# A change to a kernel

A Trainium2 kernel in raw Bass. Each change is traced through the code before it is run; then its result is given, and at the end why.

## The inputs

From the reference program:

~~~python
D_MODEL = 1024
BATCH = 1
SEQ = 512
DEPTH = 2
N_A_LAYERS = DEPTH // 2
N_B_LAYERS = DEPTH - N_A_LAYERS
NORM_EPS = 1e-6
RWKV_HEAD = 64
RWKV_HEADS = D_MODEL // RWKV_HEAD
DECAY_LORA = max(32, int(round(1.8 * (D_MODEL ** 0.5) / 32)) * 32)
AAA_LORA = max(32, int(round(1.8 * (D_MODEL ** 0.5) / 32)) * 32)
GATE_LORA = max(32, int(round(0.6 * (D_MODEL ** 0.8) / 32)) * 32)
GN_EPS = RWKV_HEAD * 1e-5
N_SHIFT_MIX = 6
DIL_PATTERNS = ((128, 1), (512, 4), (2048, 16))
N_DIL_GROUPS = len(DIL_PATTERNS)
DIL_HEADS = 8
DIL_HEAD_DIM = 64
Q_WIDTH = N_DIL_GROUPS * DIL_HEADS * DIL_HEAD_DIM
ATTN_OUT_WIDTH = DIL_HEADS * DIL_HEAD_DIM
N_EXPERT_GROUPS = 4
EXPERTS_PER_GROUP = 4
N_EXPERTS = N_EXPERT_GROUPS * EXPERTS_PER_GROUP
TOP_K_INNER = 2
EXPERT_HIDDEN = D_MODEL // 2
kernel_name = "yoco_rwkv7_dilated_hmoe"
~~~

The reference program's inputs, by name, type and shape:

~~~text
x: float32 [1, 512, 1024]
norm_mix_g: float32 [2, 1024]
norm_ffn_g: float32 [2, 1024]
rwkv_mu: float32 [1, 6, 1024]
rwkv_w_r: float32 [1, 1024, 1024]
rwkv_w_k: float32 [1, 1024, 1024]
rwkv_w_v: float32 [1, 1024, 1024]
rwkv_w0: float32 [1, 1024]
rwkv_w1: float32 [1, 1024, 64]
rwkv_w2: float32 [1, 64, 1024]
rwkv_a0: float32 [1, 1024]
rwkv_a1: float32 [1, 1024, 64]
rwkv_a2: float32 [1, 64, 1024]
rwkv_g1: float32 [1, 1024, 160]
rwkv_g2: float32 [1, 160, 1024]
rwkv_k_k: float32 [1, 1024]
rwkv_k_a: float32 [1, 1024]
rwkv_r_k: float32 [1, 16, 64]
rwkv_ln_w: float32 [1, 1024]
rwkv_ln_b: float32 [1, 1024]
rwkv_w_o: float32 [1, 1024, 1024]
kv_norm_g: float32 [1024]
w_kv: float32 [1024, 3072]
attn_w_q: float32 [1, 1024, 1536]
attn_w_o: float32 [1, 512, 1024]
moe_w_grp: float32 [2, 1024, 4]
moe_b_grp: float32 [2, 4]
moe_w_exp: float32 [2, 1024, 16]
moe_b_exp: float32 [2, 16]
moe_w_gate: float32 [2, 16, 1024, 512]
moe_w_up: float32 [2, 16, 1024, 512]
moe_w_down: float32 [2, 16, 512, 1024]
final_norm_g: float32 [1024]
~~~

## The kernel

This version passes the check below. Parts that the changes do not touch are left out, as marked.

~~~python
import concourse.bass as bass
from concourse import mybir
from contextlib import ExitStack
fp32 = mybir.dt.float32
i32 = mybir.dt.int32
fp32r = mybir.dt.float32r
ALU = mybir.AluOpType
ACT = mybir.ActivationFunctionType
AX = mybir.AxisListType
P = 128
T = 512
D = 1024
J = T // P
KT = D // P
HD = 64
H = D // HD
LORA = 64
GLORA = 160
C = 64
NC = T // C
# ... lines 21 to 27 left out
        self.eng, self.sem, self.base, self.n = eng, sem, 0, 0
# ... lines 29 to 32 left out
    def wait(self):
        self.eng.wait_ge(self.sem, self.base + self.n)
# ... lines 35 to 38 left out
        self.before, self.per = self.base + self.n, per
# ... lines 40 to 56 left out
    def sb(self, name, shape, dt=fp32):
        return self.enter_context(self.nc.sbuf_tensor(self.stage + name, shape, dt))
    def ps(self, name, shape, dt=fp32):
        return self.enter_context(self.nc.psum_tensor(self.stage + name, shape, dt))
    def sem(self, name):
        self.sems.append(self.nc.alloc_semaphore(self.stage + name))
        return self.sems[-1]
def rwkv_project(nc, io, g, rw):
    with Scope(nc, "project") as s:
# ... lines 66 to 75 left out
        ss = s.sb("ss", [P, J])
        rstd = s.sb("rstd", [P, J])
        r, k, w, a = rw["r"], rw["k"], rw["w"], rw["a"]
        flat = lambda t: t[:, :, :].rearrange("p a b -> p (a b)")
# ... lines 80 to 91 left out
        bank = g["bank"]
# ... lines 93 to 132 left out
                nc.vector.scalar_tensor_tensor(out=xtemp[:, kt % 2, :], in0=xx[:, kt, :], scalar=g["par"][:, mu + kt:mu + kt + 1],
                                               in1=xT[:, kt, 1:T + 1], op0=ALU.mult, op1=ALU.add).then_inc(temp_ok, 1)
# ... lines 135 to 265 left out
        def move(eng, who, name, i, u):
            b = bank[u % 8]
            eng.wait_ge(unit, u + 1)
# ... lines 269 to 275 left out
            if name == "w":
                if i == 1:
                    eng.wait_ge(g_stored, 16 * J)
                return nc.scalar.activation(w[:, i - 1, :], b[:, :], ACT.Sigmoid, bias=g["par"][:, W0 + i - 1:W0 + i])
            if name == "a":
                if i == 1:
                    eng.wait_ge(v_stored, 16 * J)
# ... lines 283 to 293 left out
        def _(act):
            act.wait_ge(x_in, 16)
            for j in range(J):
                nc.scalar.activation(xx[:, 0:2, :].rearrange("p a b -> p (a b)"), xtok[:, j, :], ACT.Square, accum_out=ss[:, j:j + 1]).then_inc(sumsq, 1)
                act.wait_ge(sumsq, j + 1)
            nc.scalar.activation(ss[:, :], ss[:, :], ACT.Sqrt, scale=1.0 / D, bias=g["eps"][:, 0:1]).then_inc(rms, 1)
            act.wait_ge(par_ok, 1)
            for kt in range(0, KT, 2):
                act.wait_ge(tr, kt + 1)
                nc.scalar.activation(xT[:, kt, 1:T + 1], bank[kt][:, :], ACT.Copy, scale=g["par"][:, GMIX + kt:GMIX + kt + 1]).then_inc(ev_t, 1)
# ... lines 304 to 329 left out
        def _(dve):
            dve.wait_ge(par_tr, 1)
            nc.vector.tensor_copy(g["par"][:, :], bank[7][:, 0:P]).then_inc(par_ok, 1)
            nc.vector.memset(xT[:, :, 0:1], 0.0).then_inc(zero_ok, 1)
            dve.wait_ge(rms, 1)
            nc.vector.reciprocal(rstd[:, :], ss[:, :]).then_inc(rstd_ok, 1)
# ... lines 336 to 339 left out
            for kt in range(1, KT, 2):
                dve.wait_ge(tr, kt + 1)
                nc.vector.tensor_scalar(xT[:, kt, 1:T + 1], bank[kt][:, :], g["par"][:, GMIX + kt:GMIX + kt + 1], None, ALU.mult).then_inc(ev_t, 1)
# ... lines 343 to 349 left out
            def mix(name, free):
                if free:
                    dve.wait_ge(unit, free)
                at = MU + KT * dict(order)[name]
                for kt in range(KT):
                    nc.vector.scalar_tensor_tensor(out=xm[:, kt, :], in0=xx[:, kt, :], scalar=g["par"][:, at + kt:at + kt + 1],
                                                   in1=xT[:, kt, 1:T + 1], op0=ALU.mult, op1=ALU.add).then_inc(mixed, 1)
# ... lines 357 to 378 left out
def rwkv_operands(nc, io, g, rw):
    with Scope(nc, "operands") as s:
        r, k, w, a, n, e1, e2, tmp = (rw[x] for x in ["r", "k", "w", "a", "n", "e1", "e2", "tmp"])
# ... lines 382 to 386 left out
        bank = g["bank"]
# ... lines 388 to 391 left out
        def _(dve):
            ch = Chain(dve, order)
            par = g["par"]
# ... lines 395 to 397 left out
            nc.vector.tensor_scalar(omk[:, :], par[:, KA_:KA_ + KT], -1.0, 1.0, ALU.mult, ALU.add).then_inc(small, 1)
            for i in range(2):
                nc.vector.tensor_scalar(hsel[:, :, i], par[:, RK_:RK_ + KT], g["blockones"][:, HD * i:HD * i + 1], None, ALU.mult).then_inc(small, 1)
            for m in range(KT):
                nc.vector.tensor_scalar(n[:, m, :], k[:, m, :], par[:, KK_ + m:KK_ + m + 1], None, ALU.mult).then_inc(n_ok, 1)
            ch.wait()
            for m in range(KT):
                nc.vector.tensor_tensor_scan(e1[:, m, :], reset[:, :], w[:, m, :], 0.0, ALU.mult, ALU.add).then_inc(cs_ok, 1)
# ... lines 406 to 420 left out
            nc.vector.tensor_copy(g["bonus"][:, :, :], bank[0][:, 0:J * H].rearrange("p (j h) -> p j h", j=J))
            dve.wait_ge(exp_ok, 3)
            for i in range(2):
                nc.vector.tensor_copy(rw["pc"][:, :, KT * i:KT * i + KT].rearrange("p c m -> p m c"), e1[HD * i:HD * i + HD, :, C - 1:T:C])
        @block.gpsimd
        def _(pool):
            ch = Chain(pool, pool_order)
            for m, pattern, per_partition in ((of_head[:, :, :], [[P, KT], [-HD, H]], 1), (to_head[:, :, :], [[P, KT], [1, P]], -HD)):
                ch.link(nc.gpsimd.memset(m, 1.0))
                ch.link(nc.gpsimd.affine_select(out=m, in_=m, compare_op=ALU.is_ge, fill=0.0, base=0, pattern=pattern, channel_multiplier=per_partition))
                nc.gpsimd.affine_select(out=m, in_=m, compare_op=ALU.is_ge, fill=0.0, base=HD - 1, pattern=[[-a, b] for a, b in pattern],
                                        channel_multiplier=-per_partition).then_inc(sel_ok, 1)
            for m in range(KT):
                pool.wait_ge(cs_ok, m + 1)
                nc.gpsimd.tensor_tensor(w[:, m, :], e1[:, m, :], w[:, m, :], ALU.subtract).then_inc(ex_ok, 1)
# ... lines 436 to 443 left out
        def _(act):
            par = g["par"]
            for m in range(KT):
                nc.scalar.activation(tmp[:, m, :], k[:, m, :], ACT.Square, scale=par[:, KK_ + m:KK_ + m + 1]).then_inc(sq_ok, 1)
            act.wait_ge(sum_ok, 1)
            nc.scalar.activation(norms[:, :], bank[0][0:H, :], ACT.Sqrt).then_inc(root_ok, 1)
            act.wait_ge(small, 3)
            for m in range(KT):
                nc.scalar.activation(tmp[:, m, :], a[:, m, :], ACT.Identity, scale=par[:, KA_ + m:KA_ + m + 1], bias=omk[:, m:m + 1]).then_inc(rate_ok, 1)
# ... lines 453 to 455 left out
            nc.scalar.activation(e2[:, :, :], e1[:, :, :], ACT.Exp, scale=-DECAY).then_inc(exp_ok, 1)
            act.wait_ge(exp_ok, 2)
            nc.scalar.activation(e1[:, :, :], e1[:, :, :], ACT.Exp, scale=DECAY).then_inc(exp_ok, 1)
        @block.tensor
        def _(pe):
            pe.wait_ge(sel_ok, 2)
            for m in range(KT):
                pe.wait_ge(sq_ok, m + 1)
                last = nc.tensor.matmul(bank[0][0:H, :], of_head[:, m, :], tmp[:, m, :], start=m == 0, stop=m == KT - 1)
            last.then_inc(sum_ok, 1)
            pe.wait_ge(rcp_ok, 1)
            for m in range(KT):
                nc.tensor.matmul(bank[m][:, :], to_head[:, m, :], norms[:, :], start=True, stop=True).then_inc(spread_ok, 1)
            pe.wait_ge(small, 3)
            pe.wait_ge(nn_ok, 1)
            for m in range(KT):
                pe.wait_ge(rk_ok, m + 1)
                for j in range(J):
                    last = nc.tensor.matmul(bank[0][:, H * j + 2 * m:H * j + 2 * m + 2], tmp[:, m, j:T:J], hsel[:, m, :], start=True, stop=True)
            last.then_inc(bonus_mm, 1)
def rwkv_chunks(nc, io, g, rw):
    PAIRS, GP = H // 2, 4
    with Scope(nc, "chunks") as s:
        r, k, w, a, n, e1, e2, tmp = (rw[x] for x in ["r", "k", "w", "a", "n", "e1", "e2", "tmp"])
        tf = tmp[:, :, :].rearrange("p a b -> p (a b)")
# ... lines 481 to 574 stand in the diff
                    src = bank[6 + b][:, :].rearrange("p (m r k) -> p m r k", m=GP, r=2)
# ... lines 576 to 598 stand in the diff
                for gr in range(2):
                    wait("fe_done", 2, gr + 1)
# ... lines 601 to 637 stand in the diff
                        nc.vector.tensor_tensor(be[half(q // 2), pairs(q % 2), 1, :], b[0:C, :, C:2 * C], spread(mask[0:C, C:2 * C], GP), ALU.mult).then_inc(sem["me_ok"], 1)
                        nc.vector.tensor_tensor(first[C:P, GP * q:GP * q + GP, :], b[C:P, :, :], spread(mask[C:P, :], GP), ALU.mult).then_inc(sem["me_ok"], 1)
                wait("y_st", 16, 0)
                for b in range(2):
                    wait("o1_done", 2, b + 1)
                    nc.vector.tensor_copy(ybuf[C:P, heads(b), :], bank[4 + b][C:P, :].rearrange("p (h v) -> p h v", h=8)).then_inc(sem["yp_ev"], 1)
                for gr in range(2):
                    wait("fe_done", 2, gr + 1)
                    nc.vector.tensor_copy(second[0:C, GP * gr:GP * gr + GP, :], bank[gr][0:C, :].rearrange("p (h x) -> p h x", h=GP)).then_inc(sem["fe_ev_d"], 1)
                wait("dec_ok", 2, 2)
                wait("yp_ev", 2, 2)
                for b in range(2):
                    wait("o2_done", 2, b + 1)
                    o = bank[4 + b][:, :].rearrange("p (h v) -> p h v", h=8)
                    nc.vector.tensor_tensor(sv[0:C, heads(b), :], o[0:C, :, :], decayed[:, heads(b), :], ALU.add).then_inc(sem["so_ev"], 1)
# ... lines 653 to 665 stand in the diff
                for m in range(KT):
                    ins = nc.tensor.transpose(bank[6 + m // 4][:, 128 * (m % 4):128 * (m % 4) + 128], flat(BKS[:, m, :, :]), g["ident"][:, :])
                    if m % 4 == 3:
                        ins.then_inc(sem["t_done"], 1)
                wait("ar_ok", 2, 2)
# ... lines 671 to 715 stand in the diff
                for b in range(2):
                    for i in range(8):
                        ins = nc.tensor.matmul(bank[4 + b][:, HD * i:HD * i + HD], first[:, 8 * b + i, :], sv[:, 2 * i + b, :], start=True, stop=True)
# ... lines 719 to 727 stand in the diff
                    wait("yp_ev", 2, b + 1)
                    wait("fe_ev_a" if b else "fe_ev_d", 2, 2)
                    for i in range(8):
                        ins = nc.tensor.matmul(bank[4 + b][:, HD * i:HD * i + HD], second[:, 8 * b + i, :], zv[:, 2 * i + b, :], start=True, stop=True)
                    ins.then_inc(sem["o2_done"], 1)
def rwkv_finish(nc, io, g, rw):
    h = g["h"]
    with Scope(nc, "finish") as s:
        big = lambda x: rw[x][:, :, :].rearrange("p a b -> p (a b)").rearrange("p (j d) -> p j d", j=J)
        y, v, gate, sq, zT = big("r"), big("k"), big("w"), big("a"), rw["n"]
        ring = [rw[x][:, :, :] for x in ["e1", "e2"]]
        lnw, lnb = (rw["tmp"][:, 2 * i:2 * i + 2, :].rearrange("p a b -> p (a b)") for i in range(2))
        mu = s.sb("mu", [P, J, H])
        var = s.sb("var", [P, J, H])
        bank = g["bank"]
        v_in, g_in, lnw_in, lnb_in, bonus_ok = map(s.sem, ["v_in", "g_in", "lnw_in", "lnb_in", "bonus_ok"])
# ... lines 744 to 747 left out
        wide = lambda t, j: t[:, j, :].rearrange("p (h x) -> p h x", x=1).to_broadcast([P, H, HD])
        split = lambda t, j: t[:, j, :].rearrange("p (h x) -> p h x", h=H)
        block = s.enter_context(nc.Block())
        @block.sync
        def _(sp):
            tiles = lambda d: d.rearrange("(p j) d -> p j d", j=J)
            sp.dma_start(y, tiles(io["y_dram"])).then_inc(y_in, 16)
            sp.dma_start(v, tiles(io["v_dram"])).then_inc(v_in, 16)
            sp.dma_start(lnb, io["rwkv_ln_b"].to_broadcast([P, D])).then_inc(lnb_in, 16)
            sp.dma_start(lnw, io["rwkv_ln_w"].to_broadcast([P, D])).then_inc(lnw_in, 16)
# ... lines 758 to 762 left out
        def _(dve):
            dve.wait_ge(y_in, 16)
            ch = Chain(dve, order)
            for j in range(J):
                nc.vector.tensor_reduce(out=mu[:, j, :], in_=split(y, j), axis=AX.X, op=ALU.add).then_inc(mu_ok, 1)
            for j in range(J):
                dve.wait_ge(mu_ok, j + 1)
                ch.link(nc.vector.tensor_scalar(mu[:, j, :], mu[:, j, :], 1.0 / HD, None, ALU.mult))
                nc.vector.tensor_tensor(split(y, j), split(y, j), wide(mu, j), ALU.subtract).then_inc(cent_ok, 1)
            for j in range(J):
                dve.wait_ge(sq_ok, j + 1)
                nc.vector.tensor_reduce(out=var[:, j, :], in_=split(sq, j), axis=AX.X, op=ALU.add).then_inc(var_ok, 1)
            for j in range(J):
# ... lines 776 to 781 left out
                ch.link(nc.vector.tensor_tensor(y[:, j, :], y[:, j, :], v[:, j, :], ALU.add))
# ... lines 783 to 788 left out
            for u in range(2 * J):
                dve.wait_ge(o_done, u + 1)
                hh = h[:, u // 2, 512 * (u % 2):512 * (u % 2) + 512]
                nc.vector.tensor_tensor(hh, bank[u][:, :], hh, ALU.add).then_inc(h_ok, 1)
        @block.gpsimd
        def _(pool):
            ch = Chain(pool, pool_order)
            pool.wait_ge(v_in, 16)
            pool.wait_ge(lnb_in, 16)
            for j in range(J):
                ch.link(nc.gpsimd.tensor_tensor(split(v, j), split(v, j), wide(g["bonus"], j), ALU.mult))
                nc.gpsimd.tensor_tensor(v[:, j, :], v[:, j, :], lnb, ALU.add).then_inc(bonus_ok, 1)
        @block.scalar
        def _(act):
# ... lines 803 to 805 left out
            for j in range(J):
                act.wait_ge(var_ok, j + 1)
                nc.scalar.activation(var[:, j, :], var[:, j, :], ACT.Sqrt, scale=1.0 / HD, bias=g["eps"][:, 1:2]).then_inc(root_ok, 1)
            for kt in range(0, KT, 2):
                act.wait_ge(tr, kt + 1)
                nc.scalar.activation(zT[:, kt, :], bank[kt][:, :], ACT.Copy).then_inc(ev_a, 1)
# ... lines 812 to 829 left out
def moe(nc, io, g, layer):
    h, bank = g["h"], g["bank"]
# ... lines 832 to 835 left out
    with Scope(nc, f"moe{layer}") as s:
# ... lines 837 to 852 left out
        ss, rstd = s.sb("ss", [P, J]), s.sb("rstd", [P, J])
# ... lines 854 to 874 left out
        comb_ok, turn = s.sem("comb_ok"), s.sem("turn")
# ... lines 876 to 885 left out
        def start(eng, m, names):
            for x in names:
                eng.sem_inc(m[x], {"split_ok": 6, "piece_used": m["lead"]}.get(x, 1))
# ... lines 889 to 894 left out
        def split_hi(act, m, n, slot, uses):
            act.wait_ge(m["raw_in"][slot % 6], uses * 16)
            act.wait_ge(m["piece_used"], n + 1)
            nc.scalar.activation(whi[slot % SPLITS][:, :], raw[slot % 6][:, :], ACT.Copy).then_inc(m["hi_ok"], 1)
# ... lines 899 to 935 left out
        def act_tokens(act, m, c, x):
            act.wait_ge(m["xt_done"], c + 2)
            for b in range(2):
                nc.scalar.activation(xhi[x][:, 4 * b:4 * b + 4, :], bank[b][:, :].rearrange("p (k t) -> p k t", k=4), ACT.Copy).then_inc(m["xh_ok"], 1)
# ... lines 940 to 953 left out
        def act_hidden(act, m, c):
            act.wait_ge(m["ht_done"], c + 2)
            nc.scalar.activation(hhi[:, :, :], bank[4][:, :].rearrange("p (k t) -> p k t", k=4), ACT.Copy).then_inc(m["hh_ok"], 1)
# ... lines 957 to 960 left out
        def act_output(act, m, c, half, n):
            act.wait_ge(m["piece_used"], n + m["lead"] + 1)
            if half == 0:
                act.wait_ge(m["y_st"], c * 16 + 1)
            nc.scalar.activation(yo[:, 512 * half:512 * half + 512], bank[5 + half][:, :], ACT.Copy).then_inc(m["y_ok"], 1)
        def store_output(act, m, c, row):
            act.wait_ge(m["y_ok"], c * 2 + 3)
            act.dma_start(out_dram[bass.ds(row, P), :], yo[:, :]).then_inc(m["y_st"], 16)
# ... lines 969 to 988 left out
        def _(sp):
            sp.dma_start(gb[:, :], io["norm_ffn_g"][layer:layer + 1, :].to_broadcast([P, D])).then_inc(par_in, 16)
# ... lines 991 to 1053 left out
        def _(act):
# ... lines 1055 to 1069 left out
            def round_(e, x):
                first, last = (isinstance(e, int) and e == v for v in (0, NE - 1))
                todo = ([] if first else [piece(e, x, k) for k in (4, 5)]) + [piece(e + 1, 1 - x, k) for k in range(2 if last else 4)]
                hi = lambda: split_hi(act, main, *todo.pop(0))
# ... lines 1074 to 1110 left out
        def _(dve):
# ... lines 1112 to 1131 left out
            gm, psum, m1, m2, top, dd = v4[0], v4[1], v4[2], v4[3], v4[4], v4[5]
# ... lines 1133 to 1155 left out
            flat = lambda t: t[:, :, :, :].rearrange("p j g e -> p j (g e)")
# ... lines 1157 to 1185 left out
            def round_(e, x):
                first, last = (isinstance(e, int) and e == v for v in (0, NE - 1))
                todo = ([] if first else [piece(e, x, k) for k in (4, 5)]) + [piece(e + 1, 1 - x, k) for k in range(2 if last else 4)]
                lo = lambda: split_lo(dve, main, *todo.pop(0)[:2])
# ... lines 1190 to 1211 left out
            for j in range(J):
                dve.wait_ge(comb_in[j], 32)
                for k in range(2):
                    src = (xn if k == 0 else xnT2)[:, j, :]
# ... lines 1216 to 1218 left out
        def _(pe):
# ... lines 1220 to 1240 left out
            def round_(e, x):
                first, last = (isinstance(e, int) and e == v for v in (0, NE - 1))
                k = iter(range(6))
                at = lambda: piece(e, x, next(k))[:2]
# ... lines 1245 to 1271 left out
def attention(nc, io, g):
    h, bank = g["h"], g["bank"]
# ... lines 1274 to 1277 left out
    with Scope(nc, "attn") as s:
# ... lines 1279 to 1288 left out
        mask = [s.sb("mask0", [P, J, T]), s.sb("mask1", [P, P]), s.sb("mask2", [P, P])]
        residue = s.sb("residue", [P, P])
        ss, rstd = s.sb("ss", [P, J]), s.sb("rstd", [P, J])
# ... lines 1292 to 1297 left out
        pool_order, mask_ok, res_mm, m2_ok, s_done, sm_ok, max_ok, p_ok, t_done, pt_ok, o_done, o_ev = map(
# ... lines 1299 to 1317 left out
        def gain(n, k):
            gi, kind, kh = pieces[n]
            at = (GMIX + KT if kind == 1 else GKV) + 4 * kh + k
# ... lines 1321 to 1365 left out
        def _(pool):
# ... lines 1367 to 1371 left out
            def keep(m, op, fill, base, pattern, per_partition):
                ch.link(nc.gpsimd.affine_select(out=m, in_=m, compare_op=op, fill=fill, base=base, pattern=pattern, channel_multiplier=per_partition))
# ... lines 1374 to 1389 left out
        def _(act):
            nc.scalar.activation(ss[:, :], g["ss"][:, :], ACT.Sqrt, scale=1.0 / D, bias=g["eps"][:, 0:1]).then_inc(rms, 1)
            split_hi(act, 0)
            for kt in range(KT):
                act.wait_ge(tr, kt + 1)
                nc.scalar.activation(xhi[:, kt, :], bank[kt][:, :], ACT.Copy).then_inc(xh_ok, 1)
            split_hi(act, 1)
            def transposed(u):
                act.wait_ge(t_done, u + 1)
                if u >= 2:
                    act.wait_ge(o_done, u - 1)
                nc.scalar.activation(pT[u % 2], bank[6][:, :], ACT.Copy).then_inc(pt_ok, 1)
            def attend(u):
# ... lines 1403 to 1406 left out
                if u >= 2:
                    act.wait_ge(t_done, u - 1)
# ... lines 1409 to 1413 left out
            for sl in range(NPROJ // 4):
                for kh in range(2):
                    for i in range(4):
# ... lines 1417 to 1419 left out
                        if kh == 1 and u % 2 == 0:
                            act.wait_ge(unit, u + 1)
                            nc.scalar.activation(projected(u), bank_of(u)[:, :], ACT.Copy).then_inc(ev_a, 1)
# ... lines 1423 to 1431 left out
            for b in range(4):
                act.wait_ge(otr, b + 1)
                nc.scalar.activation(oh[:, b, :], bank[b][:, :], ACT.Copy).then_inc(oh_ok, 1)
# ... lines 1435 to 1438 left out
        def _(dve):
            V = nc.vector
            dve.wait_ge(rms, 1)
            V.reciprocal(rstd[:, :], ss[:, :]).then_inc(rstd_ok, 1)
# ... lines 1443 to 1450 left out
            def output(u):
                gi, hh, js = units[u]
                dve.wait_ge(o_done, u + 1)
                src = bank[7][:, 0:HD * len(js)].rearrange("p (j v) -> p j v", j=len(js))
                V.tensor_copy(oacc[gi][:, js[0]:js[0] + len(js), HD * hh:HD * hh + HD], src).then_inc(o_ev, 1)
            def attend(u):
# ... lines 1457 to 1461 left out
                if gi == 0:
                    V.scalar_tensor_tensor(out=sm[u % 2], in0=scores[:, :], scalar=SCALE, in1=mask[0][:, js[0], :], op0=ALU.mult, op1=ALU.add).then_inc(sm_ok, 1)
                    dve.wait_ge(sm_ok, u + 1)
                    V.tensor_reduce(out=negm[:, gi, js[0], hh:hh + 1], in_=sm[u % 2], axis=AX.X, op=ALU.max, negate=True).then_inc(max_ok, 1)
                else:
                    v3 = lambda x: x.rearrange("p (j t) -> p j t", j=J)
                    V.scalar_tensor_tensor(out=v3(sm[u % 2]), in0=v3(scores[:, :]), scalar=SCALE,
                                           in1=mask[gi][:, :].rearrange("p (x t) -> p x t", x=1).to_broadcast([P, J, P]), op0=ALU.mult, op1=ALU.add).then_inc(sm_ok, 1)
# ... lines 1470 to 1528 left out
            for u in range(2 * J):
                dve.wait_ge(out_done, u + 1)
                hh = h[:, u % J, 512 * (u // J):512 * (u // J) + 512]
                V.tensor_tensor(hh, bank[u][:, :], hh, ALU.add).then_inc(h_ok, 1)
        @block.tensor
        def _(pe):
# ... lines 1535 to 1555 left out
            def transposes(u):
# ... lines 1557 to 1561 left out
                ins.then_inc(t_done, 1)
# ... lines 1563 to 1629 left out
def final_norm(nc, io, g, out):
    h = g["h"]
    with Scope(nc, "final") as s:
        gb = s.sb("gb", [P, D])
        ss, rstd = s.sb("ss", [P, J]), s.sb("rstd", [P, J])
# ... lines 1635 to 1637 left out
        def _(sp):
            sp.dma_start(gb[:, :], io["final_norm_g"].rearrange("(a d) -> a d", a=1).to_broadcast([P, D])).then_inc(g_in, 16)
# ... lines 1640 to 1644 left out
        def _(act):
            nc.scalar.activation(ss[:, :], g["ss"][:, :], ACT.Sqrt, scale=1.0 / D, bias=g["eps"][:, 0:1]).then_inc(rms, 1)
        @block.vector
        def _(dve):
            dve.wait_ge(rms, 1)
            nc.vector.reciprocal(rstd[:, :], ss[:, :]).then_inc(rstd_ok, 1)
            dve.wait_ge(rstd_ok, 1)
            dve.wait_ge(g_in, 16)
            for j in range(J):
                nc.vector.scalar_tensor_tensor(out=h[:, j, :], in0=h[:, j, :], scalar=rstd[:, j:j + 1], in1=gb[:, :], op0=ALU.mult, op1=ALU.mult).then_inc(done, 1)
_EXTRA = 0
def build(nc, io, out):
    top = Scope(nc, "all")
    with top:
# ... lines 1659 to 1665 stand in the diff
        io["g_dram"] = nc.dram_tensor("g_dram", [T, D], fp32).ap()
        for i in range(2):
            io[f"xn_dram{i}"] = nc.dram_tensor(f"xn_dram{i}", [T, D], fp32).ap()
            io[f"tok_dram{i}"] = nc.dram_tensor(f"tok_dram{i}", [16 * T, 1], fp32).ap()
            io[f"out_dram{i}"] = nc.dram_tensor(f"out_dram{i}", [16 * T, D], fp32).ap()
        io["y_dram"] = nc.dram_tensor("y_dram", [T, D], fp32).ap()
        io["v_dram"] = nc.dram_tensor("v_dram", [T, D], fp32).ap()
        with nc.Block() as block:
            @block.gpsimd
            def _(pool):
                ch = Chain(pool, g["ready"])
                ones = lambda name, v=1.0: ch.inc(nc.gpsimd.memset(g[name][:, :], v))
                ones("ident", 0.0)
                ones("blockones", 0.0)
                for name in ["upper", "chmask", "lowmask", "ones"]:
                    ones(name)
                ch.inc(nc.gpsimd.memset(g["eps"][:, 0:1], NORM_EPS))
                ch.link(nc.gpsimd.memset(g["eps"][:, 1:2], GN_EPS))
                def keep(m, fill, op, base, step, per_partition):
                    ch.link(nc.gpsimd.affine_select(out=m, in_=m, compare_op=op, fill=fill, base=base,
                                                    pattern=[[step, m.shape[1]]], channel_multiplier=per_partition))
                for name, n, step, base, per_partition in (("down4", 4, -1, 4, 0), ("base16", 16, P, 0, 0), ("tokid", J, 1, 0, J)):
                    ch.link(nc.gpsimd.iota(g["ints"][:, 0:n], pattern=[[step, n]], base=base, channel_multiplier=per_partition))
                    ch.link(nc.gpsimd.tensor_copy(g[name][:, :], g["ints"][:, 0:n]))
                keep(g["ident"][:, :], 1.0, ALU.not_equal, 0, -1, 1)
                keep(g["upper"][:, :], 0.0, ALU.is_ge, -1, 1, -1)
# ... lines 1692 to 1698 stand in the diff
        with Scope(nc, "rwkv") as s:
            rw = {n: s.sb("rw_" + n, [P, KT, T]) for n in "rkwa"}
            rwkv_project(nc, io, g, rw)
            for x in ["n", "e1", "e2", "tmp"]:
                rw[x] = s.sb("rw_" + x, [P, KT, T])
            rw["pc"] = s.sb("rw_pc", [C, NC, H])
            rwkv_operands(nc, io, g, rw)
            rwkv_chunks(nc, io, g, rw)
            rwkv_finish(nc, io, g, rw)
        if _STAGE >= 2:
            moe(nc, io, g, 0)
        if _STAGE >= 3:
            attention(nc, io, g)
        if _STAGE >= 4:
            moe(nc, io, g, 1)
# ... lines 1714 to 1734 left out
    arrays, io = {}, {}
# ... lines 1736 to 1738 left out
        io[name] = nc.dram_tensor(f"in_{name}_dram", a.shape, _mybir.dt.from_np(a.dtype), kind="ExternalInput").ap()
# ... lines 1740 to 1743 left out
~~~

## The check

Each version is built for the chip and then run in the instruction-level simulator with its race detector on. The run must end, and the outputs must be finite and agree with the reference within bounds. A version can fail by a data race, a semaphore race, a deadlock, NaN or inf, wrong values, a read of memory that it has not written, or a refusal by the build. The simulator fills memory that was never written with NaN and refuses most reads of bytes that still belong to an earlier tile.

## Change 1, to the kernel above

~~~diff
--- before.py
+++ after.py
@@ -481,94 +481,79 @@
         AR, BK, BKS = (tf[:, 1024 * i:1024 * i + 1024].rearrange("p (m x t) -> p m x t", m=KT, x=2) for i in range(3))
         first = s.sb("first", [P, H, 2 * C])
         second = s.sb("second", [P, H, 2 * C])
-        nq = s.sb("nq", [P, PAIRS, 2, C])
-        nt = s.sb("nt", [P, PAIRS, C])
+        pw = [s.sb(f"pw{i}", [P, PAIRS, 2, C]) for i in range(2)]
+        qq = s.sb("qq", [P, PAIRS, C])
         be = s.sb("be", [P, PAIRS, 2, C])
-        n_diag, t_diag, q_diag = (s.sb(x, [P, PAIRS, 2 * C]) for x in ["n_diag", "t_diag", "q_diag"])
         sv = s.sb("sv", [P, H, HD])
         zv = s.sb("zv", [P, H, HD])
         decayed = s.sb("decayed", [C, H, HD])
         ybuf = s.sb("ybuf", [P, H, HD])
         bank = g["bank"]
-        names = ["ar_ok", "bk_ok", "bks_ok", "lh_ok", "mm_done", "n_done", "t_done", "tm_ok", "me_ok", "ne_ok", "te_ok", "q_ok", "nq_done", "nt_done", "td_ok", "nd_ok",
-                 "nq_ev", "nt_ev", "o1_done", "z_ev", "yp_ev", "fe_done", "fe_ev_d", "fe_ev_a", "o2_done", "so_ev", "dec_ok", "v_in", "y_st"]
+        names = ["ar_ok", "bk_ok", "bks_ok", "lh_ok", "mm_done", "n_done", "t_done", "tm_ok", "me_ok", "ne_ok", "te_ok", "q_ok", "pow_done", "q_done",
+                 "q_ev", "pow_ev", "o1_done", "z_ev", "yp_ev", "fe_done", "fe_ev_d", "fe_ev_a", "o2_done", "so_ev", "dec_ok", "v_in", "y_st"]
         sem = {x: s.sem(x) for x in names}
-        setup, zeroed, turn = s.sem("setup"), s.sem("zeroed"), s.sem("turn")
+        setup = s.sem("setup")
         heads = lambda b: slice(b, H, 2)
         half = lambda b: slice(C * b, C * b + C)
         pairs = lambda gr: slice(GP * gr, GP * gr + GP)
         spread = lambda t, m: t.rearrange("p (x t) -> p x t", x=1).to_broadcast([t.shape[0], m, t.shape[1]])
         QUARTERS = [0, 2, 1, 3]
-        NW, TW = [1, 2, 2, 2, 1, 2], [3, 3, 3, 3, 2]
-        NQ_PER, NT_PER = 2 * sum(NW), 2 * sum(TW)
-        nq_after = lambda lv, gr: 2 * sum(NW[:lv]) + (gr + 1) * NW[lv]
-        nt_after = lambda lv, gr: 2 * sum(TW[:lv]) + (gr + 1) * TW[lv]
-        nt_later = [1, 1, 1, 1, 0]
-        ND_PER = 2 + 2 * 8
-        nd_after = lambda lv, gr: 2 + 4 * lv + 2 * (gr + 1)
+        q_after = lambda lv, gr: 2 * (lv - 1) + gr + 1
+        pow_after = lambda lv, gr: 2 * lv + gr + 1
         block = s.enter_context(nc.Block())
         def waiter(eng, c):
-            return lambda name, per, k: eng.wait_ge(sem[name], c * per + (k + 1))
+            def wait(name, per, k):
+                if c * per + k:
+                    eng.wait_ge(sem[name], c * per + k)
+            return wait
         @block.sync
         def _(sp):
-            for x in ["v_in", "y_st"]:
-                sp.sem_inc(sem[x], 1)
-            with sp.Fori(0, NC) as c:
+            for c in range(NC):
                 wait = waiter(sp, c)
                 wait("o2_done", 2, 0)
-                src = io["v_dram"][bass.ds(c * C, C), :]
+                src = io["v_dram"][slice(c * C, c * C + C), :]
                 sp.dma_start(sv[C:P, :, :].rearrange("p h v -> p (h v)"), src).then_inc(sem["v_in"], 16)
                 sp.dma_start(zv[C:P, :, :].rearrange("p h v -> p (h v)"), src).then_inc(sem["v_in"], 16)
                 wait("so_ev", 4, 4)
-                sp.dma_start(io["y_dram"][bass.ds(c * C, C), :], ybuf[C:P, :, :].rearrange("p h v -> p (h v)")).then_inc(sem["y_st"], 16)
-            sp.wait_ge(sem["y_st"], 16 * NC + 1)
+                sp.dma_start(io["y_dram"][slice(c * C, c * C + C), :], ybuf[C:P, :, :].rearrange("p h v -> p (h v)")).then_inc(sem["y_st"], 16)
+            sp.wait_ge(sem["y_st"], 16 * NC)
         @block.gpsimd
         def _(pool):
-            for x in ["ar_ok", "bk_ok", "bks_ok", "lh_ok", "q_ok", "dec_ok"]:
-                pool.sem_inc(sem[x], 1)
             nc.gpsimd.memset(sv[0:C, :, :], 0.0).then_inc(setup, 1)
             pool.wait_ge(setup, 1)
             nc.gpsimd.memset(second[C:P, :, C:2 * C], 0.0).then_inc(setup, 1)
             pool.wait_ge(setup, 2)
-            with pool.Fori(0, NC) as c:
+            for c in range(NC):
                 wait = waiter(pool, c)
                 wait("t_done", 2, 0)
-                wait("n_done", 2, 0)
-                pool.sem_inc(turn, 1)
-                at = bass.ds(c * C, C)
+                wait("n_done", 1, 0)
+                at = slice(c * C, c * C + C)
                 nc.gpsimd.tensor_tensor(BK[:, :, 0, :], a[:, :, at], e2[:, :, at], ALU.mult).then_inc(sem["bk_ok"], 1)
                 nc.gpsimd.tensor_tensor(BK[:, :, 1, :], k[:, :, at], e2[:, :, at], ALU.mult).then_inc(sem["bk_ok"], 1)
-                last_decay = e1[:, :, bass.ds(c * C + (C - 1), 1)].to_broadcast([P, KT, C])
+                last_decay = e1[:, :, c * C + (C - 1):c * C + C].to_broadcast([P, KT, C])
                 for i in range(2):
                     wait("bk_ok", 2, i + 1)
-                    pool.sem_inc(turn, 1)
                     nc.gpsimd.tensor_tensor(BKS[:, :, i, :], BK[:, :, i, :], last_decay, ALU.mult).then_inc(sem["bks_ok"], 1)
                 wait("lh_ok", 2, 0)
-                pool.sem_inc(turn, 1)
                 nc.gpsimd.tensor_tensor(AR[:, :, 0, :], n[:, :, at], w[:, :, at], ALU.mult).then_inc(sem["ar_ok"], 1)
                 nc.gpsimd.tensor_tensor(AR[:, :, 1, :], r[:, :, at], e1[:, :, at], ALU.mult).then_inc(sem["ar_ok"], 1)
                 wait("ar_ok", 2, 2)
                 wait("o1_done", 2, 0)
                 for i in range(2):
-                    pool.sem_inc(turn, 1)
                     nc.gpsimd.tensor_copy(first[0:C, 8 * i:8 * i + 8, :], AR[half(i), :, :, :].rearrange("p m x t -> p m (x t)")).then_inc(sem["lh_ok"], 1)
                     wait("lh_ok", 2, i + 1)
                 wait("so_ev", 4, 0)
                 for i in range(2):
-                    pool.sem_inc(turn, 1)
                     nc.gpsimd.tensor_tensor(decayed[:, i::2, :], sv[0:C, i::2, :],
-                                            rw["pc"][:, bass.ds(c, 1), KT * i:KT * i + KT].rearrange("p a (m x) -> p (a m) x", x=1).to_broadcast([C, KT, HD]),
+                                            rw["pc"][:, c:c + 1, KT * i:KT * i + KT].rearrange("p a (m x) -> p (a m) x", x=1).to_broadcast([C, KT, HD]),
                                             ALU.mult).then_inc(sem["dec_ok"], 1)
                     wait("dec_ok", 2, i + 1)
-                wait("ne_ok", 2, 2)
+                wait("ne_ok", 1, 1)
                 for gr in range(2):
-                    nc.gpsimd.tensor_tensor(nq[:, pairs(gr), 1, :], nq[:, pairs(gr), 0, :], spread(g["ident2"][:, :], GP), ALU.add).then_inc(sem["q_ok"], 1)
+                    nc.gpsimd.tensor_tensor(qq[:, pairs(gr), :], pw[0][:, pairs(gr), 0, :], spread(g["ident2"][:, :], GP), ALU.add).then_inc(sem["q_ok"], 1)
         @block.scalar
         def _(act):
-            for x in ["te_ok", "td_ok", "nd_ok", "nt_ev", "z_ev", "fe_ev_a"]:
-                act.sem_inc(sem[x], 1)
-            act.wait_ge(zeroed, 3)
-            with act.Fori(0, NC) as c:
+            for c in range(NC):
                 wait = waiter(act, c)
                 for b in range(2):
                     wait("t_done", 2, b + 1)
@@ -576,23 +561,14 @@
                     for par in range(2):
                         nc.scalar.activation(be[half(par), pairs(b), 0, :], src[0:C, :, par, :], ACT.Copy).then_inc(sem["te_ok"], 1)
                         nc.scalar.activation(second[C:P, 8 * par + GP * b:8 * par + GP * b + GP, 0:C], src[C:P, :, par, :], ACT.Copy).then_inc(sem["te_ok"], 1)
-                for i, q in enumerate(QUARTERS):
-                    wait("tm_ok", 4, i + 1)
-                    nc.scalar.activation(t_diag[half(q // 2), pairs(q % 2), half(q // 2)], nt[half(q // 2), pairs(q % 2), :], ACT.Copy).then_inc(sem["td_ok"], 1)
-                for b in range(2):
-                    wait("ne_ok", 2, b + 1)
-                    nc.scalar.activation(n_diag[half(b), :, half(b)], nq[half(b), :, 0, :], ACT.Copy).then_inc(sem["nd_ok"], 1)
                 for lv in range(5):
                     for gr in range(2):
-                        wait("nt_done", 10, 2 * lv + gr + 1)
-                        src = bank[4 + gr][:, 0:GP * C].rearrange("p (h t) -> p h t", h=GP)
-                        for b in range(2):
-                            nc.scalar.activation(t_diag[half(b), pairs(gr), half(b)], src[half(b), :, :], ACT.Copy).then_inc(sem["nt_ev"], 1)
-                        if lv < 4:
-                            nc.scalar.activation(nt[:, pairs(gr), :], src, ACT.Copy).then_inc(sem["nt_ev"], 1)
-                            wait("nq_ev", NQ_PER, nq_after(lv, gr))
-                            for b in range(2):
-                                nc.scalar.activation(n_diag[half(b), pairs(gr), half(b)], nq[half(b), pairs(gr), 0, :], ACT.Copy).then_inc(sem["nd_ok"], 1)
+                        wait("pow_done", 10, pow_after(lv, gr))
+                        if lv == 0:
+                            wait("q_ok", 2, gr + 1)
+                        lo = 0 if lv < 4 else 1
+                        src = bank[4 + gr][:, :].rearrange("p (h x t) -> p h x t", h=GP, x=2)
+                        nc.scalar.activation(pw[(lv + 1) % 2][:, pairs(gr), lo:2, :], src[:, :, lo:2, :], ACT.Copy).then_inc(sem["pow_ev"], 1)
                 for b in range(2):
                     wait("o1_done", 2, b + 1)
                     nc.scalar.activation(zv[0:C, heads(b), :], bank[4 + b][0:C, :].rearrange("p (h v) -> p h v", h=8), ACT.Copy).then_inc(sem["z_ev"], 1)
@@ -601,37 +577,22 @@
                     nc.scalar.activation(second[0:C, 8 + GP * gr:8 + GP * gr + GP, :], bank[gr][C:P, :].rearrange("p (h x) -> p h x", h=GP), ACT.Copy).then_inc(sem["fe_ev_a"], 1)
         @block.vector
         def _(dve):
-            for x in ["tm_ok", "me_ok", "ne_ok", "nq_ev", "yp_ev", "fe_ev_d", "so_ev"]:
-                dve.sem_inc(sem[x], 1)
             mask = g["chmask"]
-            for t in (n_diag, t_diag, q_diag):
-                nc.vector.memset(t[:, :, :], 0.0).then_inc(zeroed, 1)
-            dve.wait_ge(zeroed, 3)
-            with dve.Fori(0, NC) as c:
+            for c in range(NC):
                 wait = waiter(dve, c)
                 for i, q in enumerate(QUARTERS):
                     wait("mm_done", 4, i + 1)
                     b = bank[q][:, :].rearrange("p (h x) -> p h x", h=GP)
-                    nc.vector.tensor_tensor(nt[half(q // 2), pairs(q % 2), :], b[0:C, :, 0:C], spread(mask[0:C, 0:C], GP), ALU.mult).then_inc(sem["tm_ok"], 1)
-                for b in range(2):
-                    wait("n_done", 2, b + 1)
-                    nc.vector.tensor_tensor(nq[half(b), :, 0, :], bank[4 + b][0:C, :].rearrange("p (h t) -> p h t", h=8),
-                                            spread(g["lowmask"][:, :], 8), ALU.mult).then_inc(sem["ne_ok"], 1)
+                    nc.vector.tensor_tensor(pw[0][half(q // 2), pairs(q % 2), 1, :], b[0:C, :, 0:C], spread(mask[0:C, 0:C], GP), ALU.mult).then_inc(sem["tm_ok"], 1)
+                wait("n_done", 1, 1)
+                nc.vector.tensor_tensor(pw[0][:, :, 0, :], bank[4][:, :].rearrange("p (h t) -> p h t", h=PAIRS), spread(g["lowmask"][:, :], PAIRS), ALU.mult).then_inc(sem["ne_ok"], 1)
                 for lv in range(6):
                     for gr in range(2):
-                        wait("nq_done", 12, 2 * lv + gr + 1)
-                        b = bank[6 + gr][:, :].rearrange("p (h x t) -> p h x t", h=GP, x=2)
-                        at = pairs(gr)
-                        if lv == 0:
-                            wait("q_ok", 2, gr + 1)
-                        if 0 < lv < 5:
-                            nc.vector.tensor_tensor(nq[:, at, 1, :], b[:, :, 1, :], nq[:, at, 1, :], ALU.add).then_inc(sem["nq_ev"], 1)
-                        if lv < 4:
-                            wait("nd_ok", ND_PER, nd_after(lv - 1, gr) if lv else 2)
-                            nc.vector.tensor_copy(nq[:, at, 0, :], b[:, :, 0, :]).then_inc(sem["nq_ev"], 1)
-                        for x in range(2):
-                            if lv == 5:
-                                nc.vector.tensor_tensor(q_diag[half(x), at, half(x)], b[half(x), :, 1, :], nq[half(x), at, 1, :], ALU.add).then_inc(sem["nq_ev"], 1)
+                        if lv > 0:
+                            wait("q_done", 10, q_after(lv, gr))
+                            if lv == 1:
+                                wait("q_ok", 2, gr + 1)
+                            nc.vector.tensor_tensor(qq[:, pairs(gr), :], bank[6 + gr][:, 0:GP * C].rearrange("p (h t) -> p h t", h=GP), qq[:, pairs(gr), :], ALU.add).then_inc(sem["q_ev"], 1)
                     if lv < 4:
                         q = QUARTERS[lv]
                         b = bank[q][:, :].rearrange("p (h x) -> p h x", h=GP)
@@ -653,13 +614,10 @@
                     nc.vector.tensor_tensor(ybuf[C:P, heads(b), :], o[C:P, :, :], ybuf[C:P, heads(b), :], ALU.add).then_inc(sem["so_ev"], 1)
         @block.tensor
         def _(pe):
-            for x in ["mm_done", "n_done", "t_done", "nq_done", "nt_done", "o1_done", "fe_done", "o2_done"]:
-                pe.sem_inc(sem[x], 1)
             pe.wait_ge(setup, 2)
-            pe.wait_ge(zeroed, 3)
             head = lambda place: (2 * place, 0) if place < 8 else (2 * (place - 8) + 1, 1)
             flat = lambda t: t.rearrange("p x t -> p (x t)")
-            with pe.Fori(0, NC) as c:
+            for c in range(NC):
                 wait = waiter(pe, c)
                 wait("bks_ok", 2, 2)
                 wait("te_ok", 8, 0)
@@ -671,45 +629,42 @@
                 wait("bk_ok", 2, 2)
                 wait("fe_ev_d", 2, 0)
                 wait("fe_ev_a", 2, 0)
-                for q in QUARTERS:
-                    for place in range(GP * q, GP * q + GP):
-                        h, par = head(place)
-                        ins = nc.tensor.matmul(bank[q][:, 128 * (place % 4):128 * (place % 4) + 128],
-                                               flat(BK[half(par), h // 2, :, :]), flat(AR[half(par), h // 2, :, :]), start=True, stop=True)
-                    ins.then_inc(sem["mm_done"], 1)
+                for two in (QUARTERS[0:2], QUARTERS[2:4]):
+                    for i in range(GP):
+                        for q in two:
+                            h, par = head(GP * q + i)
+                            ins = nc.tensor.matmul(bank[q][:, 128 * i:128 * i + 128],
+                                                   flat(BK[half(par), h // 2, :, :]), flat(AR[half(par), h // 2, :, :]), start=True, stop=True)
+                            if i == GP - 1:
+                                ins.then_inc(sem["mm_done"], 1)
                 wait("so_ev", 4, 0)
-                pe.sem_inc(turn, 1)
-                for place in range(H):
-                    h, par = head(place)
-                    ins = nc.tensor.matmul(bank[4 + place // 8][0:C, C * (place % 8):C * (place % 8) + C],
-                                           AR[half(par), h // 2, 0, :], BK[half(par), h // 2, 0, :], start=True, stop=True)
-                    if place % 8 == 7:
-                        ins.then_inc(sem["n_done"], 1)
+                for m in range(PAIRS):
+                    for b in range(2):
+                        ins = nc.tensor.matmul(bank[4][half(b), C * m:C * m + C], AR[half(b), m, 0, :], BK[half(b), m, 0, :], start=True, stop=True)
+                ins.then_inc(sem["n_done"], 1)
                 for lv in range(6):
                     for gr in range(2):
                         if lv == 0:
-                            wait("ne_ok", 2, 2)
+                            wait("ne_ok", 1, 1)
                             wait("te_ok", 8, 4 * (gr + 1))
-                            wait("td_ok", 4, 2 * (gr + 1))
+                            wait("tm_ok", 4, 2 * (gr + 1))
                         else:
-                            wait("nq_ev", NQ_PER, nq_after(lv - 1, gr))
-                            wait("nt_ev", NT_PER, nt_after(lv - 1, gr) - nt_later[lv - 1])
-                        if lv == 1:
-                            wait("q_ok", 2, gr + 1)
-                        lo, hi = (0, 1) if lv == 0 else (0, 2) if lv < 4 else (1, 2)
-                        for i in range(GP):
-                            ins = nc.tensor.matmul(bank[6 + gr][:, 2 * C * i + C * lo:2 * C * i + C * hi], t_diag[:, GP * gr + i, :],
-                                                   flat(nq[:, GP * gr + i, lo:hi, :]), start=True, stop=True)
-                        ins.then_inc(sem["nq_done"], 1)
+                            wait("pow_ev", 10, pow_after(lv - 1, gr))
+                        now = pw[lv % 2]
+                        at = lambda i: GP * gr + i
+                        place = lambda i, x: slice(2 * C * i + C * x, 2 * C * i + C * x + C)
+                        for x in range(2) if lv < 4 else (1,) if lv == 4 else ():
+                            for i in range(GP):
+                                for b in range(2):
+                                    ins = nc.tensor.matmul(bank[4 + gr][half(b), place(i, x)], now[half(b), at(i), 1 - x, :], now[half(b), at(i), x, :], start=True, stop=True)
                         if lv < 5:
-                            if lv == 0:
-                                wait("nd_ok", ND_PER, 2)
-                            else:
-                                wait("nd_ok", ND_PER, nd_after(lv - 1, gr))
-                                wait("nt_ev", NT_PER, nt_after(lv - 1, gr))
+                            ins.then_inc(sem["pow_done"], 1)
+                        if lv > 0:
+                            wait("q_ok", 2, gr + 1) if lv == 1 else wait("q_ev", 10, q_after(lv - 1, gr))
                             for i in range(GP):
-                                ins = nc.tensor.matmul(bank[4 + gr][:, C * i:C * i + C], n_diag[:, GP * gr + i, :], nt[:, GP * gr + i, :], start=True, stop=True)
-                            ins.then_inc(sem["nt_done"], 1)
+                                for b in range(2):
+                                    ins = nc.tensor.matmul(bank[6 + gr][half(b), C * i:C * i + C], now[half(b), at(i), 1, :], qq[half(b), at(i), :], start=True, stop=True)
+                            ins.then_inc(sem["q_done"], 1)
                 wait("lh_ok", 2, 2)
                 wait("v_in", 32, 32)
                 wait("me_ok", 8, 8)
@@ -719,9 +674,11 @@
                     ins.then_inc(sem["o1_done"], 1)
                 wait("te_ok", 8, 8)
                 for gr in range(2):
-                    wait("nq_ev", NQ_PER, nq_after(5, gr))
+                    wait("q_ev", 10, q_after(5, gr))
                     for i in range(GP):
-                        ins = nc.tensor.matmul(bank[gr][:, 128 * i:128 * i + 128], q_diag[:, GP * gr + i, :], flat(be[:, GP * gr + i, :, :]), start=True, stop=True)
+                        for b in range(2):
+                            ins = nc.tensor.matmul(bank[gr][half(b), 128 * i:128 * i + 128], qq[half(b), GP * gr + i, :], flat(be[half(b), GP * gr + i, :, :]),
+                                                   start=True, stop=True)
                     ins.then_inc(sem["fe_done"], 1)
                 for b in range(2):
                     wait("z_ev", 2, b + 1)
@@ -1659,7 +1616,7 @@
         g = {
             "ident": top.sb("ident", [P, P]), "par": top.sb("par", [P, P]), "eps": top.sb("eps", [P, 2]),
             "blockones": top.sb("blockones", [P, P]), "chmask": top.sb("chmask", [P, P]), "upper": top.sb("upper", [P, P]), "ones": top.sb("ones", [P, P]), "h": top.sb("h", [P, J, D]),
-            "ident2": top.sb("ident2", [P, C]), "down4": top.sb("down4", [P, 4]), "base16": top.sb("base16", [P, 16]), "tokid": top.sb("tokid", [P, J]), "ints": top.sb("ints", [P, 16], i32), "lowmask": top.sb("lowmask", [C, C]), "bonus": top.sb("bonus", [P, J, H]), "ss": top.sb("ss", [P, J]),
+            "ident2": top.sb("ident2", [P, C]), "down4": top.sb("down4", [P, 4]), "base16": top.sb("base16", [P, 16]), "tokid": top.sb("tokid", [P, J]), "ints": top.sb("ints", [P, 16], i32), "lowmask": top.sb("lowmask", [P, C]), "bonus": top.sb("bonus", [P, J, H]), "ss": top.sb("ss", [P, J]),
             "bank": [top.ps(f"bank{i}", [P, 512]) for i in range(8)],
             "ready": top.sem("constants_ready"),
         }
@@ -1692,7 +1649,8 @@
                 for rows, base in ((P, C), (C, 0)):
                     for x in range(2):
                         keep(g["chmask"][0:rows, C * x:C * x + C], 0.0, ALU.is_ge, base - 1 + x, 1, -1)
-                keep(g["lowmask"][:, :], 0.0, ALU.is_ge, -1, -1, 1)
+                for i in range(2):
+                    keep(g["lowmask"][HD * i:HD * i + HD, :], 0.0, ALU.is_ge, -1, -1, 1)
                 for i in range(2):
                     ch.link(nc.gpsimd.tensor_copy(g["ident2"][HD * i:HD * i + HD, :], g["ident"][HD * i:HD * i + HD, HD * i:HD * i + HD]))
                     ch.link(nc.gpsimd.memset(g["blockones"][HD * i:HD * i + HD, HD * i:HD * i + HD], 1.0))
~~~

### Trace

1. Hunks in order.
 - Buffers: `nq`, `nt` and three `*_diag` go; `pw[0..1]` [P,8,2,64] and `qq` [P,8,64] arrive. Semaphores `pow_done`, `q_done`, `q_ev`, `pow_ev` replace the nq/nt/nd/td ones; `zeroed` and `turn` go.
 - `waiter`: threshold `c*per+k`, skipped at zero; every `Fori` becomes a Python loop and the initial `sem_inc` of 1 goes.
 - SP, Pool: static slices; `n_done` per is 1, `ne_ok` per is 1; `qq` = `pw[0]` slot 0 + `ident2`.
 - ACT: evacuates banks 4, 5 into `pw[(lv+1)%2]`.
 - DVE: masks into `pw[0]`, adds banks 6, 7 into `qq`.
 - PE: quarters interleaved in twos; N goes to bank 4 on both halves; power and q matmuls run per half; fe runs per half in banks 0, 1.
 - Constants: `lowmask` grows to [P,C] and is selected per half.

2. Thresholds. Semaphores now start at 0 and waits ask `c*per+k`, formerly +1 on both sides, so the two agree. For c=0, k=0 there is no wait, which is right for a free buffer. SP's final wait is 16*8 = 128, and eight stores give 128. `v_in` gets 32 per trip and PE waits 32c+32. The next trip's loads are issued only after `o2_done` reaches 2(c+1), so increments of two trips do not mix.

3. Counts per trip. `pow_done`: lv 0..4 × gr 0..1 = 10, with `pow_after(0,0)=1` and `pow_after(4,1)=10`. `pow_ev`: ACT gives the same 10. `q_done`: lv 1..5 gives 10, with `q_after(1,0)=1` and `q_after(5,1)=10`; `q_ev` is 10. `n_done` is 1 and `ne_ok` is 1. `tm_ok` is 4 and `mm_done` is 4. All match the per arguments.

4. Quarter order. The first two are (0,2). For i=0..3 the matmuls alternate bank 0 and bank 2, and at i=3 bank 0 increments, then bank 2; then come banks 1, 3. Is `mm_done` k still quarter `QUARTERS[k-1]`? The order is 0, 2, 1, 3, as DVE expects. DVE reading bank 0 at value 1 meets PE's quarter matmuls only in banks 2, 1, 3. Heads of q=0 have par 0 and of q=2 par 1, so the two row tiles write separate banks.

5. Algebra. A matmul gives lhsT.T @ rhs. With slot 0 = N and slot 1 = T = N^T, x=0 gives T.T@N = N² and x=1 gives N.T@T = T². The q product is T.T@qq, that is N^(2^lv)·Q. lv=1 reads `pw[1]` = N²; lv=2 reads `pw[0]` = N⁴; lv=5 reads `pw[1]` slot 1 = T^32. At lv 4 only x=1 is made, from `pw[0]` slots 0 and 1, both written at lv 3. Q starts as I+N and is updated at lv 1..5, the same product as the old code.

6. First writes of `pw[0]`. Slot 1: q=0 fills half 0 pairs 0-3, q=2 half 1 pairs 0-3, q=1 and 3 pairs 4-7. PE for gr waits `tm_ok` 2(gr+1), exactly its two quarters. Slot 0 is written by one op from `bank[4]` [128,512], covered by `bank[4][half(b), C*m:C*m+C]` for m 0..7. The pair index m matches the old `place % 8`, and the half matches par.

7. Could ACT overwrite `pw` under a reader? At lv it writes `pw[(lv+1)%2]`, read by PE at lv-1. It waits `pow_done` of lv; q matmuls of lv-1 for both gr stand earlier in PE's program, and the Trainium skill's tensor engine page says matmuls start and complete in program order. Pool's read of `pw[0]` for `qq` must precede ACT's lv 1 write: ACT waits `q_ok` gr+1 at lv 0. DVE's write of `pw[0]` in the next trip follows `mm_done`, behind PE's lv 4 reads and its `pow_ev` wait covering ACT's lv 3 writes. Closed.

8. `qq`: DVE at lv 1 waits `q_done` and `q_ok`. At lv 2 its own lv 1 result is ordered by PE's `wait("q_ev", ...)` before the q matmul whose `q_done` it awaits. Pool's next write of `qq` follows `ne_ok` of c+1, behind `n_done`, behind the fe matmuls of c. Closed.

9. Banks 4, 5. PE's N write waits `so_ev` 4c, after DVE has read o2. `pow(0)` overwrites bank 4 after `ne_ok`, when DVE has read N. `pow(lv)` waits `pow_ev` of lv-1 for that gr. o1 writes bank 4, 5 after lv 5's `pow_ev` waits, 9 and 10, so ACT has finished. For x=0,1 the columns `128i+64x` fill 512, one bank.

10. Banks 6, 7. Transposes are read by ACT under `te_ok` 4 and 8, and lv 0 waits these before lv 1 writes. q(lv) waits `q_ev` of lv-1. The next trip's transposes come after `q_ev` 10. ACT reads banks 4/5 while DVE reads 6/7 or 0-3. Bank 4 under DVE for N is not touched by ACT until `pow_done`. Closed.

11. Two row tiles in one bank. `bank[4+gr][half(b), ...]` with operands in `half(b)` puts tile (0,0) on quadrants 0-1 and (64,64) on quadrants 2-3, possibly at once. Does that collide? The Trainium skill's PSUM page quotes a vendor guide forbidding different row tiles in one bank, yet its measured error between row tiles is for one bank × quadrant, and its rule guards by bank × quadrant. Quadrants differ here. `start=True` clears bits only on written quadrants, and no group accumulates. A strict bank-only check would object; some risk remains.

12. fe: `bank[gr][half(b)]` = Q.T @ be per half, as the diagonal form gave, 128 columns for i 0..3. It waits `me_ok` 8, so DVE has left banks 0-3; `q_ev` 9 or 10 gives final `qq`. `be` slots come under `te_ok` 8 and `me_ok` 8. All rows are written, and the dropped zero blocks have no remaining reader.

13. Deadlock. Pool reaches `ne_ok` after waits on previous-trip values and its own; PE makes N without `q_ok`; ACT lv 0 needs `q_ok`, which needs only `ne_ok`. DVE's lv 0 has no wait beyond its mask work, and lv 1 needs `q_done`, which needs `pow_ev` and `q_ok`. `te` comes first on ACT and depends on transposes alone. No cycle.

14. Removed `turn` increments had no waiter in the printed lines. Pool reuse: BK and AR writes wait `n_done` c, behind the mm matmuls, and AR also waits `lh_ok` 2c. BKS waits on `t_done` 2c. `decayed` waits `so_ev`.

15. `lowmask`: memset covers all 128 rows, then `keep` on each 64-row slice with base -1, step -1, multiplier 1. Is the row index counted from the slice start? If absolute, rows 64-127 would stay unmasked and N wrong there. The Trainium skill does not say. No printed `keep` call before the change starts at row 64, so this stays a risk; equal bases suit a slice-relative index. The added link only lengthens Pool's own chain; readers come in later blocks. `chmask` is unchanged.

16. Legality and space. DVE's N op has one PSUM and one SBUF input, both starting at 0. fp32 matmuls keep lhsT and rhs on the same half, outputs at start 0 or 64. ACT's lv 4 shapes are [128,4,1,64] on both sides. Space falls from 18432 to 10240 bytes per partition.

17. Weighing. Orders, counts and algebra close. The riskiest new access is ACT's overwrite of `pw[0]` at lv 1, closed by `wait("q_ok", 2, gr + 1)` at lv 0 and PE order. Remaining doubts are the slice-relative row index (wrong values) and the shared bank of two row tiles. The forecast is that the version passes.

Verdict before the run: it passes the check (chance of passing: 83 in 100).

### Result

The version passed the check. It also gave the right result on a Trainium2 chip.

## Why change 1 passed

A near version failed with a data race:

~~~text
PsumBankConflict: PSUM bank conflict (core 0): Activation READ(all_bank6) and the earlier DVE READ(all_bank6) both use PSUM bank 6, partitions 0-31, and nothing orders them: the earlier instruction is DVE instruction #171 and engine Activation is only synchronized with DVE instructions through #168.
Prior Instruction I-2294 : DVE TensorTensor wait:S[chunks_q_ok]>=1 out=[dt.float32@chunks_nq_set+64:[[1024, 128], [128, 4], [1, 64]]] in=[dt.float32@all_bank6_set+64:[[512, 128], [128, 4], [1, 64]], dt.float32@chunks_nq_set+64:[[1024, 128], [128, 4], [1, 64]]] op=AluOpType.add  update:S[chunks_q_ev]++1
[cut]
~~~

From that version to this one (the hunks that bear on the fault; 5 others are left out):

~~~diff
--- before.py
+++ after.py
@@ -565,11 +564,10 @@
                 for lv in range(5):
                     for gr in range(2):
-                        wait("nt_done", 10, 2 * lv + gr + 1)
-                        nc.scalar.activation(nt[:, pairs(gr), :], bank[4 + gr][:, 0:GP * C].rearrange("p (h t) -> p h t", h=GP), ACT.Copy).then_inc(sem["nt_ev"], 1)
+                        wait("pow_done", 10, pow_after(lv, gr))
                         if lv == 0:
                             wait("q_ok", 2, gr + 1)
-                        if lv < 4:
-                            nc.scalar.activation(nq[:, pairs(gr), 0, :], bank[6 + gr][:, :].rearrange("p (h x t) -> p h x t", h=GP, x=2)[:, :, 0, :],
-                                                 ACT.Copy).then_inc(sem["n_ev"], 1)
+                        lo = 0 if lv < 4 else 1
+                        src = bank[4 + gr][:, :].rearrange("p (h x t) -> p h x t", h=GP, x=2)
+                        nc.scalar.activation(pw[(lv + 1) % 2][:, pairs(gr), lo:2, :], src[:, :, lo:2, :], ACT.Copy).then_inc(sem["pow_ev"], 1)
                 for b in range(2):
                     wait("o1_done", 2, b + 1)
@@ -586,16 +584,14 @@
                     wait("mm_done", 4, i + 1)
                     b = bank[q][:, :].rearrange("p (h x) -> p h x", h=GP)
-                    nc.vector.tensor_tensor(nt[half(q // 2), pairs(q % 2), :], b[0:C, :, 0:C], spread(mask[0:C, 0:C], GP), ALU.mult).then_inc(sem["tm_ok"], 1)
+                    nc.vector.tensor_tensor(pw[0][half(q // 2), pairs(q % 2), 1, :], b[0:C, :, 0:C], spread(mask[0:C, 0:C], GP), ALU.mult).then_inc(sem["tm_ok"], 1)
                 wait("n_done", 1, 1)
-                nc.vector.tensor_tensor(nq[:, :, 0, :], bank[4][:, :].rearrange("p (h t) -> p h t", h=PAIRS), spread(g["lowmask"][:, :], PAIRS), ALU.mult).then_inc(sem["ne_ok"], 1)
+                nc.vector.tensor_tensor(pw[0][:, :, 0, :], bank[4][:, :].rearrange("p (h t) -> p h t", h=PAIRS), spread(g["lowmask"][:, :], PAIRS), ALU.mult).then_inc(sem["ne_ok"], 1)
                 for lv in range(6):
                     for gr in range(2):
                         if lv > 0:
-                            wait("nq_done", 12, 2 * lv + gr + 1)
+                            wait("q_done", 10, q_after(lv, gr))
                             if lv == 1:
                                 wait("q_ok", 2, gr + 1)
-                            b = bank[6 + gr][:, :].rearrange("p (h x t) -> p h x t", h=GP, x=2)
-                            at = pairs(gr)
-                            nc.vector.tensor_tensor(nq[:, at, 1, :], b[:, :, 1, :], nq[:, at, 1, :], ALU.add).then_inc(sem["q_ev"], 1)
+                            nc.vector.tensor_tensor(qq[:, pairs(gr), :], bank[6 + gr][:, 0:GP * C].rearrange("p (h t) -> p h t", h=GP), qq[:, pairs(gr), :], ALU.add).then_inc(sem["q_ev"], 1)
                     if lv < 4:
                         q = QUARTERS[lv]
@@ -654,23 +650,20 @@
                             wait("tm_ok", 4, 2 * (gr + 1))
                         else:
-                            wait("nt_ev", NT_PER, nt_after(lv - 1, gr))
-                            if lv < 5:
-                                wait("n_ev", N_PER, n_after(lv - 1, gr))
-                            if lv == 1:
-                                wait("q_ok", 2, gr + 1)
-                            else:
-                                wait("q_ev", Q_PER, q_after(lv - 1, gr))
-                        lo, hi = (0, 1) if lv == 0 else (0, 2) if lv < 4 else (1, 2)
-                        for i in range(GP):
-                            for b in range(2):
-                                ins = nc.tensor.matmul(bank[6 + gr][half(b), 2 * C * i + C * lo:2 * C * i + C * hi], nt[half(b), GP * gr + i, :],
-                                                       flat(nq[half(b), GP * gr + i, lo:hi, :]), start=True, stop=True)
-                        ins.then_inc(sem["nq_done"], 1)
-                        if lv < 5:
+                            wait("pow_ev", 10, pow_after(lv - 1, gr))
+                        now = pw[lv % 2]
+                        at = lambda i: GP * gr + i
+                        place = lambda i, x: slice(2 * C * i + C * x, 2 * C * i + C * x + C)
+                        for x in range(2) if lv < 4 else (1,) if lv == 4 else ():
                             for i in range(GP):
                                 for b in range(2):
-                                    ins = nc.tensor.matmul(bank[4 + gr][half(b), C * i:C * i + C], nq[half(b), GP * gr + i, 0, :], nt[half(b), GP * gr + i, :],
-                                                           start=True, stop=True)
-                            ins.then_inc(sem["nt_done"], 1)
+                                    ins = nc.tensor.matmul(bank[4 + gr][half(b), place(i, x)], now[half(b), at(i), 1 - x, :], now[half(b), at(i), x, :], start=True, stop=True)
+                        if lv < 5:
+                            ins.then_inc(sem["pow_done"], 1)
+                        if lv > 0:
+                            wait("q_ok", 2, gr + 1) if lv == 1 else wait("q_ev", 10, q_after(lv - 1, gr))
+                            for i in range(GP):
+                                for b in range(2):
+                                    ins = nc.tensor.matmul(bank[6 + gr][half(b), C * i:C * i + C], now[half(b), at(i), 1, :], qq[half(b), at(i), :], start=True, stop=True)
+                            ins.then_inc(sem["q_done"], 1)
                 wait("lh_ok", 2, 2)
                 wait("v_in", 32, 32)
~~~

The ladder could most easily have broken where two engines evacuate the matmul results. In the near version PE put both the N power (slot 0) and the Q product (slot 1) in `bank[6 + gr]`. ACT copied slot 0 after `nt_done`, and DVE added slot 1 after `nq_done`. The message names the DVE side, #171: its `wait:S[chunks_q_ok]>=1` and offset +64 fit lv 1, gr 0 of trip 0. ACT's instruction is cut. It is likely the lv 1 copy of `bank[6 + gr]`, since from lv 2 on PE's `q_ev` wait orders the earlier add.

The columns differ, but the deciding rule is per bank and quadrant. The message says so, and the Trainium skill's PSUM page has reads against reads colliding too.

This version puts both powers in banks 4 and 5, which ACT reads through `src = bank[4 + gr][:, :]`. The Q product alone goes to `bank[6 + gr][half(b), C * i:C * i + C]`, which DVE reads. ACT's only other reads of banks 6 and 7, the transposes, are closed by `wait("te_ok", 8, 4 * (gr + 1))`. DVE's mask read of bank 4 precedes the powers through `wait("ne_ok", 1, 1)`.

The trace in hindsight. Step 10 decided it: "ACT reads banks 4/5 while DVE reads 6/7 or 0-3", with `te_ok` 4 and 8 ahead of the Q products. That is the separation the near version lacked, though step 17 ranks the `pw[0]` overwrite as riskier.

No step in it fails.

Recounted: `pow_ev` 10 and `q_ev` 10 per trip, 16*8 = 128, and 18432 against 10240 bytes.

Step 15 left open how `affine_select` counts rows on a slice starting at 64; the correct result settles that this use masks N rightly. Step 11 left open two row tiles in one bank on different quadrants. The simulator pass settles it for the checker, and the right result on the chip shows no harm there for this kernel.

To carry over. When a change moves PSUM evacuation between ACT and DVE, list for each bank and quadrant every reader on either engine, and find the wait that orders each pair, even when both only read and their columns differ.
